# A change to a kernel

A Trainium2 kernel in raw Bass. Each change is traced through the code before it is run; then its result is given, and at the end why.

## The inputs

From the reference program:

~~~python
D_MODEL = 1024
BATCH = 1
SEQ = 512
DEPTH = 1
CHUNK = 64
MIX_WIDTH = D_MODEL
CONV_W = MIX_WIDTH // 2
LRU_W = MIX_WIDTH - CONV_W
N_CONV_HEADS = 8
N_LRU_HEADS = 8
CONV_HD = CONV_W // N_CONV_HEADS
LRU_HD = LRU_W // N_LRU_HEADS
SHORT_CONV_K = 3
LRU_CONV_K = 4
LRU_C = 8.0
N_IN = 3 * CONV_W + 2 * LRU_W
PEER_HEADS = 8
PEER_TOPK = 16
N_KEYS = 128
N_EXPERTS = N_KEYS * N_KEYS
PEER_DK = 128
PEER_DK_HALF = PEER_DK // 2
PEER_BLOCK = 128
EPS = 1e-6
Q_BLOCK = 128
A_HEADS = 8
A_HEAD_DIM = 64
A_WIDTH = A_HEADS * A_HEAD_DIM
B_HEADS = 8
B_Q_RANK = 256
B_KV_RANK = 128
B_NOPE = 64
B_ROPE = 32
B_V_DIM = 64
B_WIDTH = B_HEADS * B_V_DIM
ROPE_BASE = 10000.0
FFN_HIDDEN = 2816
NORM_EPS = 1e-6
NEG_INF = -1e30
IN_SIZES = (A_WIDTH, A_WIDTH, A_WIDTH, A_HEADS, B_Q_RANK, B_KV_RANK, B_ROPE, D_MODEL, D_MODEL)
IN_WIDTH = 3 * A_WIDTH + A_HEADS + B_Q_RANK + B_KV_RANK + B_ROPE + 2 * D_MODEL
_drawn_inputs = setup_inputs
def setup_inputs(seed=0):
    out = dict(first_inputs(seed))
    for name, value in second_inputs(seed + 1).items():
        if name != "x":
            out[name + "_2"] = value
    return out
def setup_inputs(seed=0):
    import zlib
    import numpy as np
    out = dict(_drawn_inputs(seed))
    spreads = {}
    factors = {'norm1_g': 4.772,
     'conv_b_b': 2.77,
     'b_r': 8.0,
     'b_i': 8.0,
     'gn_a': 8.0,
     'gn_b': 8.0,
     'norm2_g': 6.252,
     'norm_mix_g_2': 3.368,
     'q_a_norm_g_2': 8.0,
     'kv_a_norm_g_2': 8.0,
     'b_gate_2': 8.0,
     'norm_ffn_g_2': 6.956}
    for name, (base, spread) in spreads.items():
        noise = np.random.default_rng([zlib.crc32(name.encode()), seed]).standard_normal(out[name].shape)
        drawn = base * np.exp(spread * noise) if base else spread * noise
        out[name] = __import__('jax').numpy.asarray(drawn.astype(out[name].dtype))
    for name, factor in factors.items():
        out[name] = (out[name] * factor).astype(out[name].dtype)
    return out
~~~

## The kernel

This version passes the check below. Parts that the changes do not touch are left out, as marked.

~~~python
import math
from contextlib import ExitStack
import numpy as np
import concourse.bass as bass
from concourse import mybir
F32 = mybir.dt.float32
F32R = mybir.dt.float32r
I32 = mybir.dt.int32
U32 = mybir.dt.uint32
ALU = mybir.AluOpType
ACT = mybir.ActivationFunctionType
AX_X = mybir.AxisListType.X
P = 128
T = 512
D = 1024
KD = D // P
TB = T // P
# ... lines 18 to 20 left out
HEADS = 8
HEAD_DIM = 64
LRU_C = 8.0
TOPK = 16
# ... lines 25 to 39 stand in the diff
ATT_SCALE_A = HEAD_DIM ** -0.5
MASKED = 3 * ROPE + TB
# ... lines 42 to 44 left out
SPLIT = 3
RING = 4
# ... lines 47 to 53 stand in the diff
for _name, _n in COLUMNS:
    COLUMN_AT[_name] = _at
# ... lines 56 to 67 left out
    for _ in range(n):
# ... lines 69 to 75 left out
        self.sem, self.step, self.count, self.values, self.counting = sem, step, 0, values, counting
    def inc(self, key):
        self.count += self.step
        if self.counting:
            assert key not in self.values, key
            self.values[key] = self.count
        assert self.values[key] == self.count, key
        return self.sem, self.step
# ... lines 84 to 91 left out
class Banks:
    def __init__(self, tensors):
        self.tensors, self.order, self.at = tensors, [], {}
    def take(self, key):
        self.at[key] = len(self.order) % len(self.tensors)
        self.order.append(key)
        return self.tensors[self.at[key]]
# ... lines 99 to 119 left out
    plan += [("w_ffn_down", m, c) for m in range(KD) for c in range(3)]
    return plan
# ... lines 122 to 128 stand in the diff
    return min(BLOCK, FFN_TILES * P - PLAN[n][2] * BLOCK) if PLAN[n][0] == "w_ffn_down" else BLOCK
def block_source(a, n):
# ... lines 131 to 135 left out
def build(nc, a, out_cols, values, counting):
    with ExitStack() as ctx:
        def sb(name, shape, dt=F32, scope=ctx):
            return scope.enter_context(nc.sbuf_tensor(name, shape, dt))
        def sem(name):
            return ctx.enter_context(nc.semaphore(name))
        def signal(name, step=1):
            return Signal(sem(name), step, values.setdefault(name, {}), counting)
# ... lines 144 to 152 left out
        x_landed = [signal(f"x{k}_landed", 16) for k in range(KD)]
        c_landed = signal("c_landed", 16)
        columns_landed = signal("columns_landed", 16)
# ... lines 156 to 162 stand in the diff
        position_landed = signal("position_landed", 16)
        x_put_aside = [signal(f"x{k}_put_aside", 16) for k in range(KD)]
        x_returned = [signal(f"x{k}_returned", 16) for k in range(KD)]
# ... lines 166 to 172 left out
        banks = Banks([ctx.enter_context(nc.psum_tensor(f"bank{i}", [P, T], F32)) for i in range(N_BANKS)])
        stat_bank = ctx.enter_context(nc.psum_tensor("bank_stat", [P, T], F32))
        columns = sb("columns", [P, N_COLUMNS])
        consts = sb("consts", [P, N_CONSTS])
        scope = ExitStack()
# ... lines 178 to 180 left out
        scope = ExitStack()
# ... lines 182 to 187 left out
        h_hi = sb("h_hi", [P, KD, T], F32R)
        h_lo = sb("h_lo", [P, KD, T], F32R)
        scope = ExitStack()
        rot_hi = sb("rot_hi", [P, 2, T], F32R, scope)
        rot_lo = sb("rot_lo", [P, 2, T], F32R, scope)
        scope.close()
# ... lines 194 to 199 stand in the diff
        scope = ExitStack()
        for i in range(2):
# ... lines 202 to 211 left out
        scope = ExitStack()
# ... lines 213 to 236 left out
        scope = ExitStack()
        hidden = [sb(f"hidden{i}", [P, GROUP, T], F32, scope) for i in range(2)]
        route = ExitStack()
        top_s = sb("top_s", [P, HEADS, 2, TOPK], F32, route)
        top_i = sb("top_i", [P, HEADS, 2, TOPK], U32, route)
        sums16 = sb("sums", [P, 4, TOPK, TOPK], F32, route)
        best = sb("best", [P, HEADS, TOPK], F32, route)
# ... lines 244 to 259 stand in the diff
        position = sb("position", [P, T], I32, scope)
# ... lines 261 to 267 stand in the diff
        h_scale = sb("h_scale", [P, T], F32, att)
        final_rstd = sb("final_rstd", [P, T], F32, att)
# ... lines 270 to 276 left out
        scope = ExitStack()
# ... lines 278 to 283 left out
        scope = ExitStack()
# ... lines 285 to 316 left out
        scope = ExitStack()
# ... lines 318 to 322 left out
        def const(name):
            lo, hi = CONST_AT[name]
            return consts[:, lo:hi]
        def col(name, i=0):
            c = COLUMN_AT[name] + i
            return columns[:, c:c + 1]
# ... lines 329 to 338 left out
        def ada_done(j):
            return act["ada", j] if j < 16 and j % 2 else dve["ada", j]
        PAIR = {}
        for i, g in enumerate(MIX_ORDER):
            second = N_GROUPS - 1 - KEPT
            PAIR[g] = (i - second + 1) % 2 if i >= second else 0
        def beside_u(g):
# ... lines 346 to 355 stand in the diff
                bank = banks.take(key)
                before = banks.before(key)
                for done in (act, dve):
                    if before in done:
                        M.wait_ge(*done[before])
                return bank
            def partial(key, bank, n, m_hi, m_lo, tiles, start, stop, ready=None):
# ... lines 363 to 371 left out
                for i, (c, k) in enumerate(tiles):
                    ins = M.matmul(bank[:], lo[:, c:c + P], m_hi[k], start=False, stop=stop and i == len(tiles) - 1)
# ... lines 374 to 385 left out
            def sums(key, tiles, at, groups=False):
                n = 2 if groups else 1
                picked = const("head_pick") if groups else const("ones")[:, 0:1]
                for tb in range(TB):
                    for i, tile in enumerate(tiles):
                        ins = M.matmul(stat_bank[:, at + n * tb:at + n * tb + n], tile[:, tb * P:tb * P + P], picked,
                                       start=i == 0, stop=i == len(tiles) - 1)
                ins.then_inc(*pe.inc(key))
            def spread(key, at, expanded_values=None):
                bank = take(key)
                for tb in range(TB):
                    r = rms[:, at + tb:at + tb + 1].broadcast_to([P, P]) if expanded_values is None \
                        else expanded_values[:, tb * P:tb * P + P]
                    ins = M.matmul(bank[:, tb * P:tb * P + P], r, const("ident"), start=True, stop=True)
# ... lines 400 to 449 left out
            for h in range(HEADS + 1):
                if h < HEADS:
                    product(("q", h), BLOCK_AT["w_q", h], h_hi_tiles, h_lo_tiles, h_ready("h2") if h == 0 else None)
                if h:
                    M.wait_ge(*act["q", h - 1])
                    if h == 1:
                        M.wait_ge(*keys_landed["keys"])
                    for c in range(2):
                        bank = take(("score", h - 1, c))
                        for tb in range(TB):
                            ins = M.matmul(bank[:, tb * N_KEYS:(tb + 1) * N_KEYS],
                                           q_tile[64 * c:64 * c + 64, (h - 1) % 2, tb * P:(tb + 1) * P],
                                           keys[64 * c:64 * c + 64, h - 1, :], start=True, stop=True)
# ... lines 463 to 490 stand in the diff
                        hidden_product((g + 1) * GROUP + n)
                m_hi, m_lo = mixed[PAIR[g]]
# ... lines 493 to 525 left out
            for n in range(4):
# ... lines 527 to 529 left out
                for kk in range(2):
                    k = 2 * n + kk
                    for tb, bank in enumerate(taken):
                        w = slice(kk * 512, kk * 512 + 512)
                        t = slice(tb * P, tb * P + P)
                        ins = three(bank[:], h_hi[:, k, t], h_lo[:, k, t], w_hi[b % SPLIT][:, w], w_lo[b % SPLIT][:, w],
# ... lines 536 to 541 left out
            for n, names in enumerate(([("q_nope", p) for p in range(4)], [("q_rope", 0), ("q_swap", 0), ("q_rope", 1), ("q_swap", 1)])):
# ... lines 543 to 545 left out
                for key in names:
                    take(key)
                    at = key[1] if n == 0 else key[1] + (2 if key[0] == "q_swap" else 0)
                    for k in range(2):
# ... lines 550 to 552 left out
                        ins = latent_product(key, b, k * 512 + at * P, k, k, k == 0, k == 1)
# ... lines 554 to 571 left out
            def score(u):
                kind, h, i = UNITS[u]
# ... lines 574 to 591 left out
                if kind == 0:
                    M.matmul(bank[:, 0:n], pick_r[:, h:h + 1].broadcast_to([P, P]), bias_r[:, 0:n],
                             start=False, stop=False)
                    ins = M.matmul(bank[:, n - P:n], ident_r[:], causal_r[:], start=False, stop=True)
                else:
                    ins = M.matmul(bank[:, 0:n], q_rot[0:MASKED, h, q], k_rot[0:MASKED, 0:n], start=False, stop=True)
# ... lines 598 to 665 left out
        def scalar():
# ... lines 667 to 747 left out
            def head_squares(tiles):
# ... lines 749 to 759 left out
                at = HEAD_SUMS + 8 * tiles[0]
                S.wait_ge(*pe["head_sum", tiles[-1]])
                root(("head_root", tiles[0]), at, 8 * len(tiles), HEAD_DIM)
            def head_expand(tiles):
                for c in tiles:
                    at = HEAD_SUMS + 8 * c
# ... lines 766 to 818 left out
            for h in range(HEADS + 1):
                if h < HEADS:
# ... lines 821 to 824 left out
                    if h >= 2:
                        S.wait_ge(*pe["score", h - 2, 1])
                    S.activation(q_tile[:, h % 2, :], banks["q", h][:], ACT.Copy).then_inc(*act.inc(("q", h)))
                if h:
                    for c in range(2):
                        S.wait_ge(*pe["score", h - 1, c])
                        S.activation(scores[:, :, h - 1, c, :], banks["score", h - 1, c][:].rearrange("p (t n) -> p t n", t=TB),
                                     ACT.Copy).then_inc(*act.inc(("score", h - 1, c)))
            def hidden_gelu(j):
                g, n = divmod(j, GROUP)
                split_hi(BLOCK_AT["expert_u", j] + 3)
                S.wait_ge(*pe["u", j])
                if 2 <= g <= KEPT and n in (0, HALF):
                    S.wait_ge(*hidden_stored[g % 2][g - 2, n])
                if g > KEPT + 1 and n == 0:
                    S.wait_ge(*dve["mix_lo", g - 2, GROUP - 1])
                if g == KEPT + 1 and n in (0, HALF):
# ... lines 842 to 881 stand in the diff
                g = MIX_ORDER[i]
                S.wait_ge(*dve["mixed", g, n])
# ... lines 884 to 890 stand in the diff
                if beside_u(g):
                    for n in range(GROUP):
                        mix_hi(i, n)
                        hidden_gelu((g + 1) * GROUP + n)
                for k in range(KD):
                    split_hi(BLOCK_AT["expert_v", g * KD + k] + 3)
                    if not (KEPT <= g < N_GROUPS - 2):
                        mix_hi(i + 1, k)
                    if i == len(MIX_ORDER) - 2 and k == KD - 1:
                        S.wait_ge(*dve["angle"])
                        S.activation(table[:], table[:], ACT.Sin).then_inc(*act.inc("sine"))
                    if i == len(MIX_ORDER) - 1:
                        S.wait_ge(*dve["x2", g, k])
                        if k == 0:
                            S.wait_ge(*pe["v", MIX_ORDER[i - 1], KD - 1])
                        S.activation(h_hi[:, k, :], x[:, k, :], ACT.Copy, scale=gain_mix[:, k:k + 1]) \
                            .then_inc(*act.inc(("h3_hi", k)))
                        for s in range(2):
                            first = k == 0
                            if k > 1:
                                S.wait_ge(*pool["x2_added", s, k - 1])
                            S.activation(scaled[:, s, :] if first else square[:, s, :], x[:, k, :], ACT.Square,
                                         scale=col("final", k) if s else 1.0).then_inc(*act.inc(("x2_square", s, k)))
                        if k == KD - 2:
                            load_sqrt("x2")
            split_hi(BLOCK_AT["w_small2", 0] + 3)
            split_hi(BLOCK_AT["w_latent2", 0] + 3)
            S.wait_ge(*pe["x2_sum", 1])
            root("x2_root", 0, TB, D)
            S.wait_ge(*dve["x2_new"])
            S.activation(r_new, r_new, ACT.Sqrt, bias=col("eps"), scale=1.0 / D).then_inc(*act.inc("x2_new"))
            split_hi(BLOCK_AT["w_latent2", 1] + 3)
            S.wait_ge(*pe["h_scale"])
            S.activation(h_scale[:], banks["h_scale"][:], ACT.Copy).then_inc(*act.inc("h_scale"))
            S.wait_ge(*pe["final"])
            S.activation(final_rstd[:], banks["final"][:], ACT.Copy).then_inc(*act.inc("final"))
# ... lines 927 to 992 left out
            def exponent(u):
                kind, h, i = UNITS[u]
# ... lines 995 to 1009 left out
            for s in range(len(UNITS) + 5):
# ... lines 1011 to 1014 left out
                if s % TB == 0 and s >= 2 * TB:
                    head_no = s // TB - 2
                    kind, h = divmod(head_no, HEADS)
# ... lines 1018 to 1055 left out
        def vector():
# ... lines 1057 to 1059 left out
            def split_lo(limit):
                while split[0] < min(limit, len(PLAN)):
                    n = split[0]
                    if n not in POOL_LOW:
                        w = block_width(n)
                        V.wait_ge(*hi_done[n])
                        V.tensor_tensor(w_lo[n % SPLIT][:, 0:w], w_raw[n % RAW][:, 0:w], w_hi[n % SPLIT][:, 0:w].bitcast(F32),
                                        ALU.subtract).then_inc(*lo_dve.inc(n))
                    split[0] += 1
            def chain(ins, key=None):
                steps[0] += 1
                ins.then_inc(*dve.inc(key or ("step", steps[0])))
                V.wait_ge(*dve.now())
# ... lines 1073 to 1278 left out
            def route_tokens(tb):
                for h in range(HEADS):
                    V.wait_ge(*act["score", h, 1])
                    lockstep(*[top16(scores[:, tb, h, c, :], top_s[:, h, c, :], top_i[:, h, c, :], NEG) for c in range(2)])
                    yield
                for h in range(0, HEADS, 2):
                    lockstep(*[[sums_of(sums16[:, n], h + n)] +
                               top16(sums16[:, n].rearrange("p a b -> p (a b)"), best[:, h + n, :], best_at[:, h + n, :], 2 * NEG)
                               for n in range(2)])
                    yield
                chain(V.tensor_scalar(half_at[:, 0], best_at[:], 4, None, ALU.logical_shift_right))
# ... lines 1290 to 1297 stand in the diff
                        chain(V.tensor_tensor(sums16[:].rearrange("p h a b -> p (h a) b"),
                                              half_f[:, c, hs, :].rearrange("p h s -> p (h s)").unsqueeze(2)
                                              .broadcast_to([P, 4 * TOPK, TOPK]),
                                              const("iota16").unsqueeze(1).broadcast_to([P, 4 * TOPK, TOPK]), ALU.is_equal))
                        chain(V.tensor_tensor(sums16[:], sums16[:], top_f[:, hs, c, :].unsqueeze(2)
                                              .broadcast_to([P, 4, TOPK, TOPK]), ALU.mult))
# ... lines 1304 to 1352 stand in the diff
                    g, n = late.pop()
                    hi, lo = mixed[PAIR[g]]
                    V.wait_ge(*act["mix_hi", g, n])
                    low(("mix_lo", g, n), lo[:, n, :], hidden[g % 2][:, n, :], hi[:, n, :])
            def mix_tile(i, n):
# ... lines 1358 to 1371 stand in the diff
                    finish_mix()
            def table_steps():
                V.wait_ge(*position_landed["position"])
                yield chain(V.tensor_copy(table[:], position[:]))
                yield chain(V.tensor_scalar(table[:], table[:], col("inv_freq"), None, ALU.mult))
# ... lines 1377 to 1387 left out
            for i, g in enumerate(MIX_ORDER):
                if beside_u(g):
                    for n in range(GROUP):
                        mix_tile(i, n)
                        split_lo(BLOCK_AT["expert_u", (g + 1) * GROUP + n] + 2)
                for k in range(KD):
                    split_lo(BLOCK_AT["expert_v", g * KD + k] + 2)
                    if not (KEPT <= g < N_GROUPS - 2):
                        mix_tile(i + 1, k)
                    add_to_x(k, ("v", g, k), ("x2", g, k), ada[:, 40 + k:41 + k])
                    if i >= len(MIX_ORDER) - KEPT:
                        next(turning, None)
                    if i == len(MIX_ORDER) - 1:
                        V.wait_ge(*act["h3_hi", k])
                        V.scalar_tensor_tensor(h_lo[:, k, :], x[:, k, :], gain_mix[:, k:k + 1], h_hi[:, k, :].bitcast(F32),
                                               ALU.mult, ALU.subtract).then_inc(*dve.inc(("h3_lo", k)))
            V.wait_ge(*act["sine"])
            chain(V.tensor_scalar(table[:], table[:], col("sign"), None, ALU.mult), "table")
            def scaled_product(dst, key):
                V.wait_ge(*pe[key])
                V.tensor_tensor(dst, banks[key][:], h_scale[:], ALU.mult).then_inc(*dve.inc(key))
# ... lines 1409 to 1433 left out
            chain(V.tensor_scalar(forget[:, 0, :], small[0:8], columns[0:8, COLUMN_AT["b_forget"]:COLUMN_AT["b_forget"] + 1],
                                  None, ALU.add))
# ... lines 1436 to 1511 left out
                V.tensor_tensor(turned[:, 0, :], turned[:, 0, :], turned[:, 1, :], ALU.add).then_inc(*dve.inc(("turned", j)))
# ... lines 1513 to 1544 left out
            for s in range(len(UNITS) + 5):
# ... lines 1546 to 1551 left out
                if s % TB == 0 and s >= 2 * TB:
                    head_no = s // TB - 2
                    kind, h = divmod(head_no, HEADS)
# ... lines 1555 to 1586 left out
                V.scalar_tensor_tensor(h_lo[:, k, :], x[:, k, :], col("norm_ffn", k), h_hi[:, k, :].bitcast(F32),
                                       ALU.mult, ALU.subtract).then_inc(*dve.inc(("h4_lo", k)))
# ... lines 1589 to 1611 left out
                V.scalar_tensor_tensor(x[:, k, :], x[:, k, :], col("norm_final", k), banks["x4_spread"][:], ALU.mult, ALU.mult) \
                    .then_inc(*dve.inc(("result", k)))
        def gpsimd():
            G = nc.gpsimd
            split = [0]
            def split_lo(limit):
                while split[0] < min(limit, len(PLAN)):
                    n = split[0]
                    if n in POOL_LOW:
                        w = block_width(n)
                        G.wait_ge(*hi_done[n])
                        G.tensor_tensor(w_lo[n % SPLIT][:, 0:w], w_raw[n % RAW][:, 0:w], w_hi[n % SPLIT][:, 0:w].bitcast(F32),
                                        ALU.subtract).then_inc(*lo_pool.inc(n))
                    split[0] += 1
            def x_adds(name, k, ready):
                if k == 1:
                    G.wait_ge(*act[name + "_square", 0])
                if 1 < k < KD - 1:
                    G.wait_ge(*pool[name + "_added", k - 1])
                if 0 < k < KD - 1:
# ... lines 1632 to 1637 stand in the diff
            for k in range(KD):
                j = 2 * k + 1
                raw = ada_raw[ada_slot(j)]
                G.wait_ge(*ada_landed[ada_slot(j)][j])
                G.tensor_tensor(raw, raw, c_act[:], ALU.mult).then_inc(*pool.inc(("ada_scaled", j)))
                if k == KD - 1:
                    split_lo(1)
            G.memset(padded[:, :, 0:3], 0.0).then_inc(*pool.inc("pad"))
            for i in range(8):
                split_lo(i + 2)
            G.memset(conv_pad[:, :, 0:2], 0.0).then_inc(*pool.inc("conv_pad"))
            for i in range(8, 18):
                split_lo(i + 2)
            def head_lo(c):
                G.wait_ge(*act["y_hi", c])
                G.tensor_tensor(y_lo[c], temporary(c), y_hi[c].bitcast(F32), ALU.subtract).then_inc(*pool.inc(("y_lo", c)))
# ... lines 1654 to 1659 left out
            for k in range(KD):
                split_lo(BLOCK_AT["w_out", k] + 2)
# ... lines 1662 to 1678 stand in the diff
            load_group(0)
            load_group(1)
            G.dma_start(position[:], a["positions"]).then_inc(*position_landed.inc("position"))
# ... lines 1682 to 1684 left out
            for k in range(KD - 1):
                for s in range(2):
                    if k:
                        G.wait_ge(*act["x2_square", s, k])
                        if k > 1:
                            G.wait_ge(*pool["x2_added", s, k - 1])
# ... lines 1691 to 1708 left out
            for f in range(FFN_TILES):
# ... lines 1710 to 1712 left out
                G.tensor_tensor(silu[:, f % 2, :], silu[:, f % 2, :], ffn_scale[:], ALU.mult).then_inc(*pool.inc(("silu", f)))
            for m in range(KD):
                x_adds("x4", m, act["x4_square", m])
        def sync():
            Y = nc.sync
            loaded = [0]
            def load_weights(limit):
                while loaded[0] < min(limit, len(PLAN)):
                    n = loaded[0]
                    if n >= RAW:
                        Y.wait_ge(*lo_done(n - RAW))
                    Y.dma_start(w_raw[n % RAW][:, 0:block_width(n)], block_source(a, n)).then_inc(*raw_landed[n % RAW].inc(n))
                    loaded[0] += 1
            def load_ada(j):
                slot = ada_slot(j)
                before = [i for i in range(j) if ada_slot(i) == slot]
# ... lines 1729 to 1734 stand in the diff
            Y.dma_start(columns[:], a["columns"]).then_inc(*columns_landed.inc("columns"))
            Y.dma_start(consts[:], a["consts"]).then_inc(*consts_landed.inc("consts"))
# ... lines 1737 to 1742 left out
            Y.dma_start(gate_w[:], a["w_lru_gates"]).then_inc(*gate_w_landed.inc("gate_w"))
            for c in range(4):
                load_weights(2 * c + 5)
                load_weights(2 * c + 6)
                for j in range(3):
# ... lines 1748 to 1785 stand in the diff
                load_weights(BLOCK_AT["expert_v", last * KD + k] + 5)
                Y.wait_ge(*dve["x2", last, k])
                Y.dma_start(x_store[:, k, :], x[:, k, :]).then_inc(*x_put_aside[k].inc(k))
            load_weights(BLOCK_AT["w_latent2", 0] + 5)
            Y.wait_ge(*pe["small"])
            Y.dma_start(mask_rows[:], a["mask_rows"]).then_inc(*mask_landed.inc("mask"))
            Y.wait_ge(*dve["table"])
            for n in range(4):
                Y.dma_start(cosine[32 * n:32 * n + 32, :], table[64:96, :]).then_inc(*cosine_landed.inc(n))
            load_weights(BLOCK_AT["w_v2", 0] + 4)
            Y.wait_ge(*cosine_landed[3])
            Y.wait_ge(*dve["k_turned"])
            Y.dma_start(table[64:96, :], table[96:128, :]).then_inc(*sine_landed.inc("sine"))
            load_weights(BLOCK_AT["w_gates2", 3])
            Y.wait_ge(*pe["vb", TB - 1])
# ... lines 1801 to 1843 left out
def lay_out(i):
    f32 = np.float32
    half = ROPE // 2
    row = np.arange(P)
    inv = (10000.0 ** (-np.arange(half, dtype=np.float64) / half)).astype(f32)
    is_cos = (row >= 64) & (row < 96)
    first = (row % 32) < half
    forget_col = np.zeros((P, 1), f32)
    forget_col[0:HEADS, 0] = i["b_forget_2"][0]
    parts = {
# ... lines 1854 to 1857 left out
        "gn": np.concatenate([per_column(i["gn_a"][0]), per_column(i["gn_b"][0])], axis=1),
        "norm2": per_column(i["norm2_g"][0]), "final": per_column(i["final_g"]),
# ... lines 1860 to 1866 stand in the diff
    }
    out = {"columns": np.concatenate([parts[n] for n, _ in COLUMNS], axis=1), "consts": constant_matrices()}
# ... lines 1869 to 1897 left out
    second = np.arange(T) % P >= 64
# ... lines 1899 to 1923 left out
~~~

## The check

Each version is built for the chip and then run in the instruction-level simulator with its race detector on. The run must end, and the outputs must be finite and agree with the reference within bounds. A version can fail by a data race, a semaphore race, a deadlock, NaN or inf, wrong values, a read of memory that it has not written, or a refusal by the build. The simulator fills memory that was never written with NaN and refuses most reads of bytes that still belong to an earlier tile.

## Change 1, to the kernel above

~~~diff
--- before.py
+++ after.py
@@ -25,15 +25,10 @@
 N_KEYS = 128
 GROUP = 8
 N_GROUPS = N_KEYS // GROUP
-AHEAD = 8
+AHEAD = 15
 KEPT = AHEAD - 1
 HALF = GROUP // 2
-N_HOT = 4
-FIRST_U = 8
-PLACE_U = (16, 16, 15, 9)
-SOFTEN_AT = 12
-TOK = 16
-QUADS = P // 4
+ROUTE_STEPS = HEADS + HEADS // 2 + 4 + 2
 ROPE = 32
 NOPE = 64
 FFN_TILES = 22
@@ -47,7 +42,7 @@
 HEAD_SUMS = 16
 COLUMNS = [("b_ada", 48), ("norm1", 8), ("conv_a", 12), ("conv_b", 16), ("conv_bias", 4), ("b_r", 4),
            ("b_i", 4), ("lam", 4), ("gn", 8), ("norm2", 8), ("final", 8), ("norm_mix", 8), ("q_norm", 2),
-           ("kv_norm", 1), ("b_gate", 16), ("norm_ffn", 8), ("norm_final", 8), ("b_forget", 1),
+           ("kv_norm", 1), ("b_gate", 16), ("norm_ffn", 8), ("norm_final", 8), ("b_forget", 1), ("token", 1),
            ("inv_freq", 1), ("phase", 1), ("sign", 1), ("eps", 1)]
 COLUMN_AT = {}
 _at = 0
@@ -122,7 +117,7 @@
 MIX_ORDER = list(range(KEPT, N_GROUPS)) + list(range(KEPT))
 PLAN = weight_plan()
 BLOCK_AT = {name: n for n, name in enumerate(PLAN)}
-POOL_LOW = set(range(0, BLOCK_AT["expert_u", AHEAD * GROUP - 1] + 2)) \
+POOL_LOW = set(range(0, BLOCK_AT["expert_u", 2])) \
     | set(range(BLOCK_AT["expert_v", (MIX_ORDER[-1] + 1) * KD - 1] + 2, BLOCK_AT["w_kv_up", 0] + 2)) \
     | set(range(BLOCK_AT["w_gates2", 15] + 2, BLOCK_AT["w_branch_b", 3] + 2))
 def block_width(n):
@@ -156,7 +151,8 @@
         consts_landed = signal("consts_landed", 16)
         gate_w_landed = signal("gate_w_landed", 16)
         keys_landed = signal("keys_landed", 16)
-        stage_stored = [signal(f"stage{i}_stored", 16) for i in range(2)]
+        zeros_stored = [signal(f"zeros{tb}_stored", 16) for tb in range(TB)]
+        scattered = signal("scattered", 16)
         hidden_stored = [signal(f"hidden{i}_stored", 16) for i in range(2)]
         hidden_landed = [signal(f"hidden{i}_landed", 16) for i in range(2)]
         weight_landed = [signal(f"weight{i}_landed", 16) for i in range(2)]
@@ -194,6 +190,7 @@
         square = sb("square", [P, 2, T])
         scaled = sb("scaled", [P, 2, T])
         rms = sb("rms", [P, 96])
+        zeros = sb("zeros", [P, P])
         gain_mix = sb("gain_mix", [P, KD])
         table = sb("rotation_table", [P, T])
         first_slot = BLOCK_AT["w_branch_a", 0] % RAW
@@ -244,16 +241,16 @@
         best_at = sb("best_at", [P, HEADS, TOPK], U32, route)
         half_at = sb("half_at", [P, 2, HEADS, TOPK], U32, route)
         half_f = sb("half_f", [P, 2, HEADS, TOPK], F32, route)
-        chosen = sb("chosen", [P, 3, HEADS * TOPK], F32, route)
+        chosen = sb("chosen", [P, 2, HEADS * TOPK], F32, route)
         total = sb("total", [P, 2, HEADS], F32, route)
-        chosen_t = [sb(f"chosen_t{i}", [P, 3, P], F32, route) for i in range(2)]
-        one_hot = [sb(f"one_hot{i}", [P, 2, 4, P], F32, route) for i in range(N_HOT)]
-        stage = [sb(f"stage{i}", [P, N_GROUPS, GROUP, TOK], F32, route) for i in range(2)]
+        place_f = sb("place_f", [P, HEADS * TOPK], F32, route)
+        place = sb("place", [P, TB, HEADS * TOPK], U32, route)
+        share = sb("share", [P, TB, HEADS * TOPK], F32, route)
         scores = sb("scores", [P, TB, HEADS, 2, N_KEYS], F32, route)
+        keys = sb("keys", [P, HEADS, N_KEYS], F32, route)
         q_tile = scaled
-        keys = stage[1][:].rearrange("p g j t -> p (g j t)")[:, 0:HEADS * N_KEYS].rearrange("p (h n) -> p h n", h=HEADS)
         route.close()
-        weight = [sb(f"weight{i}", [P, T // TOK, GROUP, TOK], F32, scope) for i in range(2)]
+        weight = [sb(f"weight{i}", [P, GROUP, T], F32, scope) for i in range(2)]
         mixed_hi = sb("mixed_hi", [P, GROUP, T], F32R, scope)
         mixed_lo = sb("mixed_lo", [P, GROUP, T], F32R, scope)
         mixed = [(mixed_hi, mixed_lo), (h_hi, h_lo)]
@@ -261,7 +258,8 @@
         turns = sb("turns", [P, T], F32, scope)
         scope.close()
         hidden_store = nc.dram_tensor("hidden_store", [KEPT, P, GROUP, T], F32, kind="Internal")
-        coefs = nc.dram_tensor("expert_coefs", [N_GROUPS, P, T // TOK, GROUP, TOK], F32, kind="Internal")
+        coefs = nc.dram_tensor("expert_coefs", [TB * N_KEYS * N_KEYS * P, 1], F32, kind="Internal")
+        coefs_of = coefs[:].rearrange("(b j p t) o -> b j p (t o)", b=TB, j=N_KEYS, p=N_KEYS)
         x_store = nc.dram_tensor("x_store", [P, KD, T], F32, kind="Internal")
         gate_store = nc.dram_tensor("gate_store", [P, 16, T], F32, kind="Internal")
         att = ExitStack()
@@ -346,10 +344,9 @@
             return KEPT <= g < N_GROUPS - 1
         UNITS = [(kind, h, i) for kind in (0, 1) for h in range(HEADS) for i in range(TB)]
         block_over = {}
-        PLACING = [(tb, n, QUADS * n // PLACE_U[tb], QUADS * (n + 1) // PLACE_U[tb])
-                   for tb in range(TB) for n in range(PLACE_U[tb])]
-        def placed_block(tb, n):
-            return FIRST_U + sum(PLACE_U[:tb]) + n
+        ROUTED_AT = [[None] * HEADS + list(range(ROUTE_STEPS - HEADS))]
+        for tb in range(1, TB):
+            ROUTED_AT.append([ROUTED_AT[-1][-1] + 1 + n for n in range(ROUTE_STEPS)])
         def tensor():
             M = nc.tensor
             def take(key):
@@ -463,28 +460,8 @@
                         ins.then_inc(*pe.inc(("score", h - 1, c)))
             def hidden_product(j):
                 product(("u", j), BLOCK_AT["expert_u", j], h_hi_tiles, h_lo_tiles)
-            def turn_chosen(tb):
-                bank = take(("turn", tb))
-                M.wait_ge(*dve["routed", tb])
-                for n in range(3):
-                    ins = M.transpose(bank[:, n * P:(n + 1) * P], chosen[:, n, :], const("ident"))
-                ins.then_inc(*pe.inc(("turn", tb)))
-            def place(tb, quad):
-                bank = take(("place", tb, quad))
-                M.wait_ge(*dve["hot", tb, quad])
-                hot = one_hot[quad % N_HOT]
-                for t in range(4):
-                    ins = M.matmul(bank[:, t * P:(t + 1) * P], hot[:, 0, t, :], hot[:, 1, t, :], start=True, stop=True)
-                ins.then_inc(*pe.inc(("place", tb, quad)))
-            for j in range(FIRST_U):
+            for j in range(AHEAD * GROUP):
                 hidden_product(j)
-            turn_chosen(0)
-            for tb, n, first, end in PLACING:
-                for quad in range(first, end):
-                    place(tb, quad)
-                if n == PLACE_U[tb] - 1 and tb + 1 < TB:
-                    turn_chosen(tb + 1)
-                hidden_product(placed_block(tb, n))
             for i, g in enumerate(MIX_ORDER):
                 if beside_u(g):
                     for n in range(GROUP):
@@ -842,40 +819,13 @@
                     S.wait_ge(*hidden_stored[g % 2][g - 2, n])
                 S.activation(hidden[g % 2][:, n, :], banks["u", j][:], ACT.Gelu).then_inc(*act.inc(("u", j)))
             def soften(tb):
-                w = chosen[:, 2, :].rearrange("p (h s) -> p h s", h=HEADS)
                 S.wait_ge(*dve["shifted", tb])
-                S.activation(w, w, ACT.Exp).then_inc(*act.inc(("softened", tb)))
-            def turned(tb):
-                S.wait_ge(*pe["turn", tb])
-                if tb >= 2:
-                    S.wait_ge(*dve["hot", tb - 2, QUADS - 1])
-                S.activation(chosen_t[tb % 2][:].rearrange("p n t -> p (n t)"), banks["turn", tb][:, 0:3 * P], ACT.Copy) \
-                    .then_inc(*act.inc(("turn", tb)))
-            def placed(tb, quad):
-                t0 = 4 * quad
-                at, s = t0 % TOK, (tb * P + t0) // TOK
-                S.wait_ge(*pe["place", tb, quad])
-                if at == 0 and s >= 2:
-                    S.wait_ge(*stage_stored[s % 2][s - 2])
-                if at == 0 and s == 1:
-                    S.wait_ge(*pe["score", HEADS - 1, 1])
-                S.activation(stage[s % 2][:, :, :, at:at + 4].rearrange("p g j t -> p (g j) t"),
-                             banks["place", tb, quad][:].rearrange("p (t n) -> p n t", t=4), ACT.Copy) \
-                    .then_inc(*act.inc(("place", tb, quad)))
-            for j in range(FIRST_U):
+                S.activation(share[:, tb, :], share[:, tb, :], ACT.Exp).then_inc(*act.inc(("softened", tb)))
+            for j in range(AHEAD * GROUP):
+                for tb in range(TB):
+                    if ROUTED_AT[tb][-2] == j:
+                        soften(tb)
                 hidden_gelu(j)
-            soften(0)
-            turned(0)
-            for tb, n, first, end in PLACING:
-                if n == SOFTEN_AT and tb + 1 < TB:
-                    soften(tb + 1)
-                for quad in range(first, end):
-                    placed(tb, quad)
-                if n == PLACE_U[tb] - 1 and tb + 1 < TB:
-                    turned(tb + 1)
-                hidden_gelu(placed_block(tb, n))
-            S.wait_ge(*stage_stored[0][T // TOK - 2])
-            S.wait_ge(*stage_stored[1][T // TOK - 1])
             def mix_hi(i, n):
                 if i >= len(MIX_ORDER):
                     return
@@ -884,7 +834,7 @@
                 if n == 0 and i:
                     for pair_over in [MIX_ORDER[b] for b in range(i) if PAIR[MIX_ORDER[b]] == PAIR[g]][-1:]:
                         S.wait_ge(*pe["v", pair_over, KD - 1])
-                    if PAIR[g] and not PAIR[MIX_ORDER[i - 1]] and i > 1:
+                    if PAIR[g] and not PAIR[MIX_ORDER[i - 1]]:
                         S.wait_ge(*pe["u", N_KEYS - 1])
                 S.activation(mixed[PAIR[g]][0][:, n, :], hidden[g % 2][:, n, :], ACT.Copy).then_inc(*act.inc(("mix_hi", g, n)))
             for i, g in enumerate(MIX_ORDER):
@@ -1290,8 +1240,6 @@
                 chain(V.tensor_scalar(half_at[:, 1], best_at[:], TOPK - 1, None, ALU.bitwise_and))
                 chain(V.tensor_copy(half_f[:], half_at[:]))
                 chain(V.tensor_copy(top_f[:], top_i[:]))
-                if tb:
-                    V.wait_ge(*pe["turn", tb - 1])
                 for c in range(2):
                     for q in range(2):
                         hs = slice(4 * q, 4 * q + 4)
@@ -1304,49 +1252,26 @@
                         chain(V.tensor_reduce(chosen[:, c, 64 * q:64 * q + 64],
                                               sums16[:].rearrange("p h a b -> p (h a) b"), AX_X, ALU.add))
                         yield
-                w = chosen[:, 2, :].rearrange("p (h s) -> p h s", h=HEADS)
+                w = share[:, tb, :].rearrange("p (h s) -> p h s", h=HEADS)
                 V.tensor_tensor(w, best[:], best[:, :, 0:1].broadcast_to([P, HEADS, TOPK]), ALU.subtract) \
                     .then_inc(*dve.inc(("shifted", tb)))
+                chain(V.scalar_tensor_tensor(place_f[:], chosen[:, 1, :], float(N_KEYS), chosen[:, 0, :], ALU.mult, ALU.add))
+                chain(V.tensor_scalar(place_f[:], place_f[:], float(P), col("token"), ALU.mult, ALU.add))
+                chain(V.tensor_scalar(place[:, tb, :], place_f[:], float(tb * N_KEYS * N_KEYS * P), None, ALU.add))
                 yield
                 V.wait_ge(*act["softened", tb])
                 chain(V.tensor_reduce(total[:, 0, :], w, AX_X, ALU.add))
                 chain(V.reciprocal(total[:, 1, :], total[:, 0, :]))
                 chain(V.tensor_tensor(w, w, total[:, 1, :].unsqueeze(2).broadcast_to([P, HEADS, TOPK]), ALU.mult), ("routed", tb))
                 yield
-            def make_hot(tb, quad):
-                hot, placed, t0 = one_hot[quad % N_HOT], chosen_t[tb % 2], 4 * quad
-                if quad == 0:
-                    V.wait_ge(*act["turn", tb])
-                if quad >= N_HOT:
-                    V.wait_ge(*pe["place", tb, quad - N_HOT])
-                elif tb:
-                    V.wait_ge(*pe["place", tb - 1, QUADS - N_HOT + quad])
-                steps[0] += 1
-                V.tensor_tensor(hot[:, 0], placed[:, 0, t0:t0 + 4].unsqueeze(2).broadcast_to([P, 4, P]),
-                                const("iota").unsqueeze(1).broadcast_to([P, 4, P]), ALU.is_equal) \
-                    .then_inc(*dve.inc(("step", steps[0])))
-                for t in range(4):
-                    steps[0] += 1
-                    V.tensor_scalar(hot[:, 1, t, :], const("iota"), placed[:, 1, t0 + t:t0 + t + 1],
-                                    placed[:, 2, t0 + t:t0 + t + 1], ALU.is_equal, ALU.mult) \
-                        .then_inc(*dve.inc(("hot", tb, quad) if t == 3 else ("step", steps[0])))
-            router = route_tokens(0)
+            routers = [route_tokens(tb) for tb in range(TB)]
             for h in range(HEADS):
-                next(router)
-            for _ in router:
-                pass
-            for tb, n, first, end in PLACING:
-                if n == 0:
-                    router = route_tokens(tb + 1) if tb + 1 < TB else iter(())
-                next(router, None)
-                for quad in range(first, end):
-                    make_hot(tb, quad)
-                if n % 2 and n > 1:
-                    next(router, None)
-                if n == PLACE_U[tb] - 1:
-                    for _ in router:
-                        pass
-                split_lo(BLOCK_AT["expert_u", placed_block(tb, n)] + 2)
+                next(routers[0])
+            for j in range(AHEAD * GROUP):
+                for tb in range(TB):
+                    if j in ROUTED_AT[tb]:
+                        next(routers[tb])
+                split_lo(BLOCK_AT["expert_u", j] + 2)
             late = []
             def finish_mix():
                 if late:
@@ -1358,14 +1283,14 @@
                 if i >= len(MIX_ORDER):
                     return
                 g = MIX_ORDER[i]
-                v = hidden[g % 2][:, n, :].rearrange("p (s t) -> p s t", t=TOK)
+                v = hidden[g % 2][:, n, :]
                 if n == 0:
-                    V.wait_ge(*weight_landed[g % 2][g])
+                    V.wait_ge(*weight_landed[g % 2][g, TB - 1])
                     if g < KEPT:
                         V.wait_ge(*hidden_landed[g % 2][g])
                 if g >= KEPT:
                     V.wait_ge(*act["u", g * GROUP + n])
-                V.tensor_tensor(v, v, weight[g % 2][:, :, n, :], ALU.mult).then_inc(*dve.inc(("mixed", g, n)))
+                V.tensor_tensor(v, v, weight[g % 2][:, n, :], ALU.mult).then_inc(*dve.inc(("mixed", g, n)))
                 finish_mix()
                 late.append((g, n))
                 if n == GROUP - 1:
@@ -1632,6 +1557,7 @@
                     G.wait_ge(*ready)
                     G.tensor_tensor(scaled[:, 0, :], scaled[:, 0, :], square[:, k % 2, :], ALU.add) \
                         .then_inc(*pool.inc((name + "_added", k)))
+            G.memset(zeros[:], 0.0).then_inc(*pool.inc("zeros"))
             for k in range(KD):
                 x_adds("x", k, act["x_square", k])
             G.wait_ge(*act["c"])
@@ -1662,17 +1588,28 @@
                 x_adds("x1", k, act["x1_square", k])
             for h in range(HEADS):
                 split_lo(BLOCK_AT["w_q", h] + 2)
-            for j in range(AHEAD * GROUP):
-                split_lo(BLOCK_AT["expert_u", j] + 2)
-            G.wait_ge(*stage_stored[0][T // TOK - 2])
-            G.wait_ge(*stage_stored[1][T // TOK - 1])
+            split_lo(BLOCK_AT["expert_u", 2])
+            for tb in range(TB):
+                G.wait_ge(*zeros_stored[tb][TB * TB - 1])
+                G.wait_ge(*dve["routed", tb])
+                for h in range(HEADS):
+                    if h:
+                        G.wait_ge(*scattered[tb, h - 1, TOPK - 1])
+                    for n in range(TOPK):
+                        c = h * TOPK + n
+                        G.indirect_dma_start(out=coefs[:], out_offset=bass.IndirectOffsetOnAxis(ap=place[:, tb, c:c + 1], axis=0),
+                                             in_=share[:, tb, c:c + 1], in_offset=None, compute_op=ALU.add) \
+                            .then_inc(*scattered.inc((tb, h, n)))
+            G.wait_ge(*scattered[TB - 1, HEADS - 1, TOPK - 1])
             def load_group(i):
                 if i < len(MIX_ORDER):
                     g = MIX_ORDER[i]
                     if i >= 2:
                         G.wait_ge(*dve["mix_lo", MIX_ORDER[i - 2], GROUP - 1])
-                    G.dma_start(weight[g % 2][:].rearrange("p s j t -> p (s j t)"),
-                                coefs[g].rearrange("p s j t -> p (s j t)")).then_inc(*weight_landed[g % 2].inc(g))
+                    for tb in range(TB):
+                        G.dma_start(weight[g % 2][:, :, tb * P:tb * P + P],
+                                    coefs_of[tb, g * GROUP:g * GROUP + GROUP].rearrange("j p t -> p j t")) \
+                            .then_inc(*weight_landed[g % 2].inc((g, tb)))
                     if g < KEPT:
                         G.wait_ge(*hidden_stored[g % 2][g, HALF])
                         G.dma_start(hidden[g % 2][:], hidden_store[g]).then_inc(*hidden_landed[g % 2].inc(g))
@@ -1729,6 +1666,13 @@
                 if before:
                     Y.wait_ge(*ada_done(before[-1]))
                 Y.dma_start(ada_raw[slot], a["w_ada"][ADA_ORDER[j]]).then_inc(*ada_landed[slot].inc(j))
+            zeroed = [0]
+            def store_zeros():
+                if zeroed[0] < TB * TB * TB:
+                    tb, n = divmod(zeroed[0], TB * TB)
+                    Y.dma_start(coefs_of[tb, GROUP * n:GROUP * n + GROUP].rearrange("j p t -> p j t"),
+                                zeros[:].unsqueeze(1).broadcast_to([P, GROUP, P])).then_inc(*zeros_stored[tb].inc(n))
+                    zeroed[0] += 1
             Y.dma_start(c_act[:], a["c_rows"]).then_inc(*c_landed.inc("c"))
             for k in range(KD):
                 Y.dma_start(x[:, k, :], a["x"][:, k, :]).then_inc(*x_landed[k].inc(k))
@@ -1748,38 +1692,32 @@
                     load_ada(20 + 3 * c + j)
             for i in range(8, 20):
                 load_weights(i + 5)
+                if i == 8:
+                    Y.wait_ge(*pool["zeros"])
+                store_zeros()
                 load_ada(24 + i)
             for k in range(KD):
                 load_weights(BLOCK_AT["w_out", k] + 5)
+                store_zeros()
                 for j in ((44, 45) if k == 0 else (45 + k,) if k < 3 else ()):
                     load_ada(j)
             Y.wait_ge(*pe["out", KD - 1])
             Y.wait_ge(*act["x1_square", KD - 1])
             Y.wait_ge(*dve["gain2"])
-            Y.dma_start(keys, a["keys"]).then_inc(*keys_landed.inc("keys"))
+            Y.dma_start(keys[:], a["keys"]).then_inc(*keys_landed.inc("keys"))
             for h in range(HEADS):
                 load_weights(BLOCK_AT["w_q", h] + 5)
+                store_zeros()
             def save_hidden(j):
                 g, n = divmod(j - HALF, GROUP)
                 if j % HALF == 0 and 0 <= g < KEPT:
                     Y.wait_ge(*act["u", j - 1])
                     Y.dma_start(hidden_store[g, :, n:n + HALF, :], hidden[g % 2][:, n:n + HALF, :]) \
                         .then_inc(*hidden_stored[g % 2].inc((g, n)))
-            def store_stage(tb, quad):
-                s = (tb * P + 4 * quad) // TOK
-                Y.wait_ge(*act["place", tb, quad])
-                Y.dma_start(coefs[:, :, s, :, :].rearrange("g p j t -> p g (j t)"),
-                            stage[s % 2][:].rearrange("p g j t -> p g (j t)")).then_inc(*stage_stored[s % 2].inc(s))
-            for j in range(FIRST_U):
+            for j in range(AHEAD * GROUP):
                 load_weights(BLOCK_AT["expert_u", j] + 5)
                 save_hidden(j)
-            for tb, n, first, end in PLACING:
-                for quad in range(first, end):
-                    if 4 * quad % TOK == TOK - 4:
-                        store_stage(tb, quad)
-                j = placed_block(tb, n)
-                load_weights(BLOCK_AT["expert_u", j] + 5)
-                save_hidden(j)
+                store_zeros()
             save_hidden(AHEAD * GROUP)
             last = MIX_ORDER[-1]
             for k in range(KD):
@@ -1860,7 +1798,7 @@
         "norm_mix": per_column(i["norm_mix_g_2"][0]), "q_norm": per_column(i["q_a_norm_g_2"][0]),
         "kv_norm": per_column(i["kv_a_norm_g_2"][0]), "b_gate": per_column(i["b_gate_2"][0]),
         "norm_ffn": per_column(i["norm_ffn_g_2"][0]), "norm_final": per_column(i["norm_final_g_2"]),
-        "b_forget": forget_col, "inv_freq": inv[row % half][:, None],
+        "b_forget": forget_col, "token": row[:, None].astype(f32), "inv_freq": inv[row % half][:, None],
         "phase": np.where(is_cos, math.pi / 2, 0.0).astype(f32)[:, None],
         "sign": np.where(~is_cos & first, -1.0, 1.0).astype(f32)[:, None],
         "eps": np.full((P, 1), EPS, f32),
~~~

### Trace

**Step 1. The hunks.**
- AHEAD goes 8 → 15, so KEPT becomes 14. The placing constants go, and ROUTE_STEPS = 8+4+4+2 = 18 arrives.
- COLUMNS gains "token", filled in `lay_out`.
- POOL_LOW's first range now ends before block `expert_u` 2.
- `stage_stored` goes; `zeros_stored` (4) and `scattered` come.
- SBUF: `zeros`, `place_f`, `place`, `share` and `keys` come; `chosen_t`, `one_hot` and `stage` go; `weight` is reshaped at equal size.
- DRAM: `coefs` becomes a flat scatter target with the view `coefs_of`.
- ROUTED_AT replaces PLACING.
- PE loses turn and place. ACT loses turned and placed, and `soften` moves to `share`; its `mix_hi` loses `i > 1`.
- DVE routes by ROUTED_AT and computes `place`. `mix_tile` waits on `weight_landed[...][g, TB - 1]`.
- Pool zeroes `zeros`, scatters with accumulate, and loads weights in four DMAs.
- SP stores zeros.

**Step 2. Space.** Removed from route: stage 2×8 KiB, one_hot 4×4 KiB, chosen_t 2×1.5 KiB and one third of chosen, about 35.5 KiB. Added there: keys 4, share 2, place 2 and place_f 0.5 KiB. `zeros` adds 512 B outside, the column 4 B. Route shrinks; the total cannot be formed from the printed lines, and growth outside is small.

**Step 3. Routing schedule.** ROUTED_AT[0] = eight None, then 0..9. tb 1 takes 10..27, tb 2 28..45, tb 3 46..63. The generator yields 8 (heads) + 4 (pairs) + 4 (c,q) + 1 + 1 = 18, so each entry matches one `next`. For tb 0, "shifted" is signalled at j=8 and "softened" awaited at j=9. ACT runs `soften` at `ROUTED_AT[tb][-2] == j`, which is 8, before `hidden_gelu(8)`. DVE signals "shifted" at j=8 without needing that gelu. No cycle forms here, and 63 < 120.

**Step 4. Indices.** `place` = ((chosen1·128 + chosen0)·128 + token) + tb·2^21. The maximum is 2^23 − 1, below 2^24, so fp32 holds it exactly. `coefs_of[b, j, p, t]` puts j at stride 128·128, p at 128 and t at 1, which agrees. "token" is written from `row`, in the COLUMNS order that the concatenation follows.

**Step 5. Scatter.** Does one DMA repeat an index? It takes one column over 128 partitions, and token differs by partition, so no. The DMA page of the Trainium skill warns that accumulating DMAs on the same bytes lose additions. The sixteen DMAs of one head carry sixteen different product slots per token, hence different addresses. Different heads may meet, and `G.wait_ge(*scattered[tb, h - 1, TOPK - 1])` awaits the complete count before the next head. From (tb,7) to (tb+1,0) there is no wait, but the regions differ by 2^21 elements. Each wait is for the full total issued, so partial increments cannot satisfy it early. The final total is 512·16 = 8192. Whether the detector treats `out=coefs[:]` as a whole write for every scatter is not shown.

**Step 6. Zeros.** `store_zeros` calls: 12 + 8 + 8 = 28, then the remaining 36 during the 120 hidden trips. All 64 are issued. SP waits on `pool["zeros"]` at i=8, before the first. Pool awaits `zeros_stored[tb][15]`, the full 256 of that tb's own semaphore. Ordered.

**Step 7. Weight tiles over route memory.** `weight` is allocated after `route.close()`, so it lies over route's tiles. `load_group(0)` follows the wait for all scatters, which follows each "routed"; the scatters' own reads of `share` and `place` have landed, and scores and keys were consumed before. Within a load the DVE waits on the fourth DMA's full count, and the next load of that parity follows `mix_lo` of `MIX_ORDER[i - 2]`. This closes.

**Step 8. Hidden slots with KEPT = 14.** MIX_ORDER = [14, 15, 0, 1, …, 13]. Only g=14 is beside u. Group 15 goes to `hidden[1]`, which held 13; `if g == KEPT + 1 and n in (0, HALF)` waits on `hidden_stored[1][13, n]`. The i=0 k loop has `KEPT <= g < N_GROUPS - 2`, 14 <= 14 < 14, false, so `mix_hi(1, k)` and `mix_tile(1, k)` run there. Complete.

**Step 9. PAIR.** `second = N_GROUPS - 1 - KEPT` = 16 − 1 − 14 = 1. `PAIR[g] = (i - second + 1) % 2 if i >= second else 0` gives i=0: 0; i=1: 1; i=2: 0; i=8: 0; i=14: 0; i=15: 1. Before the change second = 8 and i=15 gave 8 % 2 = 0. The alternation has changed parity at its end.

Start of the alternation: i=1 writes mixed[1] = (h_hi, h_lo), still read by u products up to 127. Without `i > 1`, the condition is `PAIR[g] and not PAIR[MIX_ORDER[i - 1]]`, true at i=1, so ACT waits on `pe["u", N_KEYS - 1]`. That is what the edit is for, and the start is covered.

**Step 10. End of the alternation.** At i=15, g=13, PE takes `m_hi, m_lo = mixed[PAIR[g]]`, which is now (h_hi, h_lo). Each of the products v[13, 0..7] contracts over the group's eight hidden tiles, n = 0..7 of that buffer; the call itself is left out, but the buffer is [P, GROUP, T] filled tile by tile by `mix_hi`, and each k is one D-chunk of output.

In the same iteration ACT does, for each k: `S.wait_ge(*dve["x2", g, k])`, for k=0 also `S.wait_ge(*pe["v", MIX_ORDER[i - 1], KD - 1])`, then `S.activation(h_hi[:, k, :], x[:, k, :], ACT.Copy, scale=gain_mix...)`.

First trip, k=0: x2[13, 0] follows v[13, 0] only. The other wait names MIX_ORDER[14] = 12, whose pair is 0, so it protects nothing in h_hi. ACT overwrites h_hi tile 0 while v[13, 1..7] have still to read it as mixed data. Middle trip, k=3: tile 3 is replaced after v[13, 3], with v[13, 4..7] outstanding. Last trip, k=7: nothing remains to read.

Does anything order those PE reads before the ACT write? A wait that covers `pe["v", 13, 7]` would, and none of the printed ACT waits ahead of the writes for k < 7 does. The DVE write `V.scalar_tensor_tensor(h_lo[:, k, :], ...)` waits on `act["h3_hi", k]` and inherits the gap. The overview page of the Trainium skill says the engines run in parallel and synchronize only through semaphores, so program text gives no order. Earlier, the last group sat in mixed_hi/mixed_lo, and the wait on group MIX_ORDER[14], then pair 1, was exactly the release of h_hi.

**Step 11. Other places.** POOL_LOW ends at `expert_u` 2 and Pool's `split_lo` stops there, with the DVE taking the rest from j=1 on. `indirect_dma_start` with add is issued on Pool, where accumulate is allowed.

**Step 12. Weighing.** The scatter path, splits and buffer recycling hold as far as they are printed. The new KEPT value flips PAIR for the final group, so ACT and DVE overwrite h_hi/h_lo while PE still needs them for v[13, k+1..7]. That is an unordered write against read on every schedule, and it would corrupt values as well, but the detector should meet it first. A remaining doubt about indirect writes would point to the same class. The forecast is a data race.

Verdict before the run: it fails with a data race (chance of passing: 7 in 100).

### Result

The version failed with a data race.

~~~text
RaceCondition: Single-core race (core 0)
WRITE(h_hi) without proper synchronization with prior op READ(h_hi) which is PE instruction #7017, but this WRITE is only synchronized with PE instructions through #7000.
Prior Instruction I-8295 :  PE Matmult wait:S[weights_lo_by_vector]>=248 out=[dt.float32@bank4_set:[[512, 128], [1, 512]]] in=[dt.float32r@h_hi_set:[[4096, 128], [1, 512]], dt.float32r@weights_lo0_set:[[1024, 128], [1, 128]]] start_tensor_calc=False stop_tensor_calc=False tile_size=(128, 128) tile_position=(0, 0) 
Current Instruction I-14534 : ACT Activation wait:S[tensor_done]>=328 out=[dt.float32r@h_hi_set:[[4096, 128], [1, 512]]] in=[dt.float32@residual_set:[[4096, 128], [1, 512]], 0, dt.float32@gain_mix_set:[[8, 128], [1, 1]], 0] func=ActivationFunctionType.Copy  update:S[scalar_done]++1
~~~

## Why change 1 failed

Another version passed the same check. Against the failing version (the hunks that bear on the fault; one other is left out):

~~~diff
--- before.py
+++ after.py
@@ -338,8 +338,7 @@
             return act["ada", j] if j < 16 and j % 2 else dve["ada", j]
         PAIR = {}
         for i, g in enumerate(MIX_ORDER):
-            second = N_GROUPS - 1 - KEPT
-            PAIR[g] = (i - second + 1) % 2 if i >= second else 0
+            PAIR[g] = (i + 1) % 2 if i else 0
         def beside_u(g):
             return KEPT <= g < N_GROUPS - 1
         UNITS = [(kind, h, i) for kind in (0, 1) for h in range(HEADS) for i in range(TB)]
@@ -844,7 +843,7 @@
                         hidden_gelu((g + 1) * GROUP + n)
                 for k in range(KD):
                     split_hi(BLOCK_AT["expert_v", g * KD + k] + 3)
-                    if not (KEPT <= g < N_GROUPS - 2):
+                    if i:
                         mix_hi(i + 1, k)
                     if i == len(MIX_ORDER) - 2 and k == KD - 1:
                         S.wait_ge(*dve["angle"])
@@ -863,6 +862,9 @@
                                          scale=col("final", k) if s else 1.0).then_inc(*act.inc(("x2_square", s, k)))
                         if k == KD - 2:
                             load_sqrt("x2")
+                if i == 0:
+                    for n in range(GROUP):
+                        mix_hi(1, n)
             split_hi(BLOCK_AT["w_small2", 0] + 3)
             split_hi(BLOCK_AT["w_latent2", 0] + 3)
             S.wait_ge(*pe["x2_sum", 1])
@@ -1291,9 +1293,10 @@
                 if g >= KEPT:
                     V.wait_ge(*act["u", g * GROUP + n])
                 V.tensor_tensor(v, v, weight[g % 2][:, n, :], ALU.mult).then_inc(*dve.inc(("mixed", g, n)))
-                finish_mix()
-                late.append((g, n))
-                if n == GROUP - 1:
+                if i != 1:
+                    finish_mix()
+                    late.append((g, n))
+                if i != 1 and n == GROUP - 1:
                     finish_mix()
             def table_steps():
                 V.wait_ge(*position_landed["position"])
@@ -1326,6 +1328,10 @@
                         V.wait_ge(*act["h3_hi", k])
                         V.scalar_tensor_tensor(h_lo[:, k, :], x[:, k, :], gain_mix[:, k:k + 1], h_hi[:, k, :].bitcast(F32),
                                                ALU.mult, ALU.subtract).then_inc(*dve.inc(("h3_lo", k)))
+                if i == 0:
+                    for n in range(GROUP):
+                        late.append((MIX_ORDER[1], n))
+                        finish_mix()
             V.wait_ge(*act["sine"])
             chain(V.tensor_scalar(table[:], table[:], col("sign"), None, ALU.mult), "table")
             def scaled_product(dst, key):
~~~

The changed AHEAD makes KEPT 14, so `second = N_GROUPS - 1 - KEPT` is 1 and `PAIR` for i=15 is (15−1+1)%2 = 1. The last group, 13, therefore takes its multiplicands from `h_hi`/`h_lo`. In that same turn ACT writes `h_hi[:, k, :]` from `x` scaled by `gain_mix`, the write that the message shows.

ACT waits for `dve["x2", g, k]`, which is behind v[13, k] only. For k=0 it also waits for `pe["v", MIX_ORDER[i - 1], KD - 1]`, group 12, whose pair is 0. Nothing covers v[13, k+1..7]. PE #7017 is 17 past the synchronized #7000; likely this is v[13, 1] at its first low-weight matmul, reading tile 0.

In the passing kernel second was 8, so i=15 had pair 0, and i=14 had pair 1, released by that very wait.

The repair `PAIR[g] = (i + 1) % 2 if i else 0` restores pair 0 at i=15 and pair 1 at i=14, a cure. Groups 0 and 1 of the order then share a pair, so their high and low splits for i=1 move behind the i=0 product loop.

The rule comes from the code and the Trainium skill's overview: engines synchronize only through semaphores. A chip would be harmed, PE multiplying overwritten data (not run).

The trace in hindsight. Steps 9 and 10 decided it: the flipped `PAIR` at i=15, then the wait that names group 12 while v[13, 1..7] still read `h_hi`. The message confirms that pair of engines and that buffer.

Step 11 is false in "POOL_LOW ends at `expert_u` 2" and in the DVE "taking the rest": only the first range ends there; two later ranges, which begin two blocks after the last group's last v block and two blocks after `w_gates2` 15, remain Pool's. The other counts hold: 35.5 KiB removed, 18 routing steps, 64 zero stores, 512 scatters.

Step 10 inferred the product's contraction from left-out lines. The doubt in step 5 about `out=coefs[:]` is settled for the check only: the printed hunks of the repair leave the scatter code untouched and that version passed.

To carry over. When a changed constant sets the parity of alternating buffers, recompute which buffer the last trip uses, and check that whoever reuses it waits for the last reader of that trip and not for the neighbouring one.
